# A change to a kernel

A Trainium2 kernel in Tile. Each change is traced through the code before it is run; then its result is given, and at the end why.

## The inputs

From the reference program:

~~~python
D_MODEL = 1024
BATCH = 1
SEQ = 256
DEPTH = 1
CTX_LEN = 256
GRID_W = 64
N_HEADS = 8
HEAD_DIM = 64
D_ATTN = N_HEADS * 2 * HEAD_DIM
D_HYENA = D_MODEL
SHORT_CONV = 3
FILTER_EMB = 33
FILTER_ORDER = 64
DECAY_TARGET = 1e-2
FAST_DECAY_PCT = 0.3
SLOW_DECAY_PCT = 1.5
D_FF = 2816
ROPE_THETA = 10000.0
Q_BLOCK = 128
N_MOD = 9
N_PROJ = 3 * D_HYENA + 3 * D_ATTN + 2 * D_MODEL
SPLITS = (3 * D_HYENA, 3 * D_HYENA + D_ATTN, 3 * D_HYENA + 2 * D_ATTN, 3 * D_HYENA + 3 * D_ATTN)
EPS = 1e-6
kernel_name = 'hybrid_hyena_diffattn_macaron_dit_layer'
_drawn_inputs = setup_inputs
def setup_inputs(seed: int = 0) -> dict:
    key = jax.random.key(seed)
    ks = jax.random.split(key, 32)
    f32 = jnp.float32
    def nrm(k, shape, scale):
        return jax.random.normal(k, shape, f32) * scale
    return {
        'x': nrm(ks[0], (BATCH, SEQ, D_MODEL), 1.0),
        'c': nrm(ks[1], (BATCH, D_MODEL), 1.0),
        'ctx': nrm(ks[2], (BATCH, CTX_LEN, D_MODEL), 1.0),
        'c_ctx': nrm(ks[3], (D_MODEL,), 1.0),
        'w_ada': nrm(ks[4], (DEPTH, D_MODEL, N_MOD * D_MODEL), 0.5 * D_MODEL ** -0.5),
        'b_ada': nrm(ks[5], (DEPTH, N_MOD * D_MODEL), 0.01),
        'norm_g': 1.0 + nrm(ks[6], (DEPTH, 6, D_MODEL), 0.02),
        'w_ff_in': nrm(ks[7], (DEPTH, 2, D_MODEL, 2 * D_FF), D_MODEL ** -0.5),
        'w_ff_out': nrm(ks[8], (DEPTH, 2, D_FF, D_MODEL), D_FF ** -0.5),
        'w_in': nrm(ks[9], (DEPTH, D_MODEL, N_PROJ), D_MODEL ** -0.5),
        'hy_conv_w': nrm(ks[10], (DEPTH, SHORT_CONV, 3 * D_HYENA), SHORT_CONV ** -0.5),
        'hy_conv_b': nrm(ks[11], (DEPTH, 3 * D_HYENA), 0.01),
        'filt_w1': nrm(ks[12], (DEPTH, FILTER_EMB, FILTER_ORDER), FILTER_EMB ** -0.5),
        'filt_b1': nrm(ks[13], (DEPTH, FILTER_ORDER), 0.1),
        'filt_w2': nrm(ks[14], (DEPTH, FILTER_ORDER, FILTER_ORDER), FILTER_ORDER ** -0.5),
        'filt_b2': nrm(ks[15], (DEPTH, FILTER_ORDER), 0.1),
        'filt_w3': nrm(ks[16], (DEPTH, FILTER_ORDER, FILTER_ORDER), FILTER_ORDER ** -0.5),
        'filt_b3': nrm(ks[17], (DEPTH, FILTER_ORDER), 0.1),
        'filt_w4': nrm(ks[18], (DEPTH, FILTER_ORDER, 2 * D_HYENA), FILTER_ORDER ** -0.5),
        'filt_freq': 1.0 + nrm(ks[19], (DEPTH, FILTER_ORDER), 0.01),
        'hy_bias': nrm(ks[20], (DEPTH, D_HYENA), 0.1),
        'lambda_q1': nrm(ks[21], (DEPTH, HEAD_DIM), 0.1),
        'lambda_k1': nrm(ks[22], (DEPTH, HEAD_DIM), 0.1),
        'lambda_q2': nrm(ks[23], (DEPTH, HEAD_DIM), 0.1),
        'lambda_k2': nrm(ks[24], (DEPTH, HEAD_DIM), 0.1),
        'subln_g': 1.0 + nrm(ks[25], (DEPTH, 2 * HEAD_DIM), 0.02),
        'w_hy_out': nrm(ks[26], (DEPTH, D_HYENA, D_MODEL), D_HYENA ** -0.5),
        'w_da_out': nrm(ks[27], (DEPTH, D_ATTN, D_MODEL), D_ATTN ** -0.5),
        'w_o': nrm(ks[28], (DEPTH, D_MODEL, D_MODEL), D_MODEL ** -0.5),
    }
def setup_inputs(seed=0):
    import zlib
    import numpy as np
    out = dict(_drawn_inputs(seed))
    spreads = {}
    factors = {'b_ada': 3.279,
     'norm_g': 5.021,
     'hy_conv_b': 8.0,
     'filt_b1': 7.565,
     'filt_b2': 7.394,
     'filt_b3': 5.297,
     'filt_freq': 8.0,
     'lambda_q1': 8.0,
     'lambda_k1': 8.0,
     'lambda_q2': 3.217,
     'subln_g': 8.0}
    for name, (base, spread) in spreads.items():
        noise = np.random.default_rng([zlib.crc32(name.encode()), seed]).standard_normal(out[name].shape)
        drawn = base * np.exp(spread * noise) if base else spread * noise
        out[name] = jnp.asarray(drawn.astype(out[name].dtype))
    for name, factor in factors.items():
        out[name] = (out[name] * factor).astype(out[name].dtype)
    return out
~~~

## The kernel

This version passes the check below. Parts that the changes do not touch are left out, as marked.

~~~python
import math
from contextlib import ExitStack
import numpy as np
import concourse.bass as bass
import concourse.tile as tile
from concourse import mybir
from concourse._compat import with_exitstack
F32 = mybir.dt.float32
F32R = mybir.dt.float32r
I32 = mybir.dt.int32
AF = mybir.ActivationFunctionType
ALU = mybir.AluOpType
AX = mybir.AxisListType
P = 128
D = 1024
KT = D // P
SEQ = 256
CTX = 256
T2 = SEQ + CTX
DFF = 2816
FT = DFF // P
NH = 8
EPS = 1e-6
GROUPS1 = [(0, 7), (7, 14), (14, 22)]
NE, NE2 = 3, 5
MAGIC = 12582912.0
# ... lines 27 to 29 left out
PI_BELOW = 3.1415925
NRAW, NG, NT = 4, 34, 13
WARM, WARM2, WARM3, WARM4 = 9, 2, 5, 5
NF, NF1 = 4, 2
ADA = [([0] * 3 + [2, 2, 1, 2], [1] * 8), ([3] * 5 + [4] * 2, [1] * 8), ([1] * 8, [0] * 8), ([1] * 2 + [0] * 6, [0] * 8)]
V_C, V_CC, V_NG, V_BA, V_CW, V_CB, V_HB, V_SG = 0, 8, 16, 64, 136, 208, 232, 240
V_LQ1, V_LK1, V_LQ2, V_LK2, V_FB, V_FF, V_MASK = 241, 242, 243, 244, 245, 248, 249
NV = 250
class InOrder:
    pin = True
    def __init__(self, tc, engine, always=False):
        self.tc, self.engine, self.always = tc, engine, always
    def __getattr__(self, name):
        op = getattr(self.engine, name)
        def issue(*args, **kwargs):
            r = op(*args, **kwargs)
            return self.tc.keep_in_program_order(r) if InOrder.pin or self.always else r
        return issue
@with_exitstack
def tile_layer(ctx: ExitStack, tc: tile.TileContext, A: dict, out: bass.AP):
    nc = tc.nc
    PSUM = bass.MemoryType.PSUM
    act, dve, pe = (InOrder(tc, e) for e in (nc.scalar, nc.vector, nc.tensor))
    dve_late, act_late = InOrder(tc, nc.vector, True), InOrder(tc, nc.scalar, True)
    const = ctx.enter_context(tc.tile_pool(name="const", bufs=1))
    wp = ctx.enter_context(tc.tile_pool(name="wp", bufs=3))
    gp = ctx.enter_context(tc.tile_pool(name="gp", bufs=1))
    pp = ctx.enter_context(tc.tile_pool(name="pp", bufs=8, space=PSUM))
    dram = ctx.enter_context(tc.tile_pool(name="dram", bufs=1, space=bass.MemoryType.DRAM))
    def ps(name):
        return pp.tile([P, 512], F32, tag="ps", name=name)
    def G(name, dt=F32):
        return gp.tile([P, 512], dt, tag="g", bufs=NG, name=name)
    def T(name, dt=F32):
        return gp.tile([P, 512], dt, tag="t", bufs=NT, name=name)
    def S(name, n, bufs=4):
        return gp.tile([P, n], F32, tag=f"s{n}", bufs=bufs, name=name)
    class Arr:
        def __init__(self, name, n, t, dt=F32):
            self.per, self.t, self.name, self.dt, self.tiles = 512 // t, t, name, dt, {}
        def at(self, k, t0=0, t1=None):
            i, o = k // self.per, (k % self.per) * self.t
            if i not in self.tiles:
                self.tiles[i] = G(self.name, self.dt)
            return self.tiles[i][:, o + t0:o + (self.t if t1 is None else t1)]
    vec = const.tile([P, NV], F32, name="vec")
    ident = const.tile([P, P], F32, name="ident")
    rn = const.tile([P, KT], F32, name="rn")
    sc = const.tile([P, 34], F32, name="sc")
    ch = const.tile([P, KT, 4], F32R, name="ch")
    c4 = const.tile([P, NF, 4], F32, name="c4")
    xs = const.tile([P, KT, SEQ], F32, name="xs")
    hh = const.tile([P, KT, T2], F32R, name="hh")
    hl = const.tile([P, KT, T2], F32R, name="hl")
    ones = const.tile([P, P], F32, name="ones")
    modall = const.tile([P, 2, 72], F32, name="modall")
    modx, modc = modall[:, 0, :], modall[:, 1, :]
    sel = const.tile([4, 2], F32, name="sel")
    lamc = const.tile([P, 2], F32, name="lamc")
    gsall = const.tile([P, 2, KT], F32, name="gsall")
    ssum = const.tile([P, 2 * NH], F32, name="ssum")
    ssq = const.tile([P, 184], F32, name="ssq")
    mhalf = const.tile([P, 8], F32, name="mhalf")
    rowdram = dram.tile([2, KT, P], F32, name="rowdram")
    kdram = dram.tile([P, 2, 4, 512], F32, name="kdram")
    cs = Arr("cs", KT, CTX)
    def flat(w):
        return w.rearrange("p k n -> p (k n)")
    plan = [("early", q, i) for q in range(4) for i in range(2)]
    for gi, (f0, f1) in enumerate(GROUPS1):
        for r in range(2 if gi == 2 else 1):
            plan.extend(("wi1", c, g) for c in range(max(f0, NE), f1) for g in range(2))
            plan.extend(("wo1", d, gi) for d in range(KT))
# ... lines 103 to 106 left out
    for h in range(NH):
        heads.append(("win", 24 + h))
        heads.append(("win", 32 + h))
        if h < 4:
            for d in (2 * h, 2 * h + 1):
                heads += [("win", 48 + d), ("whyo", d)]
        else:
            heads.append(("win", 56 + h - 4))
    for d in range(4, 8):
        heads += [("win", 56 + d), ("wdao", 0, d - 4)]
# ... lines 117 to 125 left out
    def source(u):
        if u[0] in ("early", "early2"):
            c0, c1 = ((0, 2), (2, NE))[u[2]]
            return A["wi1" if u[0] == "early" else "wi2"][c0:c1, :, :, 2 * u[1]:2 * u[1] + 2].rearrange("c g p k n -> p (c g) (k n)")
        if u[0] in ("wi1", "wi2"):
            return A[u[0]][u[1], u[2]]
# ... lines 132 to 141 left out
    held = [("wot", 1, 2), ("wot", 1, 3), ("wo2", 0, FT - 2), ("wo2", 1, FT - 2)]
    wt = []
    raws, ready, at = [], [], [0]
    def prefetch(upto, raw_upto):
        while len(raws) < min(raw_upto, len(plan)):
            src = source(plan[len(raws)])
            raw = wp.tile([P, 1024], F32, tag="raw", bufs=NRAW, name="raw")
            n = src.shape[1] * src.shape[2]
            nc.sync.dma_start(raw[:, :n].rearrange("p (k n) -> p k n", k=src.shape[1]), src)
            raws.append((raw, n))
        while len(ready) < min(upto, len(plan)):
            raw, n = raws[len(ready)]
            pool, bufs = (wt[0], 2) if plan[len(ready)] in held else (wp, 3)
            wh = pool.tile([P, 1024], F32R, tag="wh", bufs=bufs, name="wh")
            wl = pool.tile([P, 1024], F32R, tag="wl", bufs=bufs, name="wl")
            split(raw[:, :n], wh[:, :n], wl[:, :n])
            ready.append((wh, wl))
    def W(*u, ahead=3):
        i = at[0]
        assert plan[i] == u, (plan[i], u)
        at[0] += 1
        prefetch(i + ahead, i + 3)
        w, ready[i], raws[i] = ready[i], None, None
        return w
    side = []
    def pump(n=1):
        for _ in range(n):
            for g in list(side):
                try:
                    next(g)
                except StopIteration:
                    side.remove(g)
    def drain():
        while side:
            pump()
    def split(src, hi, lo):
        act.activation(hi, src, AF.Copy)
        dve.tensor_tensor(lo, src, hi.bitcast(F32), ALU.subtract)
    def mm3(o, ah, al, bh, bl, start, stop):
        pe.matmul(o, lhsT=ah, rhs=bh, start=start, stop=False)
        pe.matmul(o, lhsT=ah, rhs=bl, start=False, stop=False)
        pe.matmul(o, lhsT=al, rhs=bh, start=False, stop=stop)
    def quarter(q, outs, w, n, j0=0):
        for lo in range(2):
            for k in range(2):
                kk = 2 * q + k
                for j, o in enumerate(outs, j0):
                    c = slice((2 * j + k) * P, (2 * j + k + 1) * P)
                    if lo:
                        pe.matmul(o, lhsT=w[0][:, c], rhs=hl[:, kk, 0:n], start=False, stop=kk == KT - 1)
                    else:
                        pe.matmul(o, lhsT=w[0][:, c], rhs=hh[:, kk, 0:n], start=kk == 0, stop=False)
                        pe.matmul(o, lhsT=w[1][:, c], rhs=hh[:, kk, 0:n], start=False, stop=False)
    def project_pairs(o, w, pairs):
        n = len(pairs)
        for k in range(n):
            c = slice(k * P, (k + 1) * P)
            t = pairs[k].shape[1] // 2
            if k < n - 1:
                pe.matmul(o, lhsT=w[0][:, c], rhs=pairs[k], start=k == 0, stop=False)
            pe.matmul(o[:, :t], lhsT=w[1][:, c], rhs=pairs[k][:, :t], start=False, stop=False)
            if k == n - 1:
                pe.matmul(o, lhsT=w[0][:, c], rhs=pairs[k], start=False, stop=True)
    def both(o, dst):
        t = o.shape[1] // 2
        lo = T("half")[:, :t]
        act.activation(lo, o[:, t:], AF.Copy)
        dve.tensor_tensor(dst, o[:, :t], lo, ALU.add)
        return dst
    def project(o, w, moving, k0=0, k1=None):
        wh, wl = w
        n = len(moving)
        for k in range(k0, n if k1 is None else k1):
            bh, bl = moving[k]
            mm3(o, wh[:, k * P:(k + 1) * P], wl[:, k * P:(k + 1) * P], bh, bl, k == 0, k == n - 1)
    def tokens(t0, t1):
        return [(hh[:, k, t0:t1], hl[:, k, t0:t1]) for k in range(KT)]
    def arrs(ah, al):
        return [(ah.at(k), al.at(k)) for k in range(KT)]
    def rsqrt_cols(y, s, n, inv):
        m = S("rs_m", 8, 6)[:, :n]
        dve.tensor_scalar(m, s, inv, EPS, ALU.mult, ALU.add)
        nc.gpsimd.tensor_tensor(y, m, mhalf[:, 0:n], ALU.pow)
    def rsqrt_tok(s0, s1, early):
        inv = 1.0 / D
        if early:
            m0 = S("rt_m", 1, 10)
            dve.tensor_scalar(m0, s0, inv, EPS, ALU.mult, ALU.add)
            return m0
        m, y = s0, S("rt_y", 1, 10)
        dve.scalar_tensor_tensor(m, s1, inv, m, ALU.mult, ALU.add)
        nc.gpsimd.tensor_tensor(y, m, mhalf[:, 0:1], ALU.pow)
        return y
    def tok_sums(acc, t):
        st = ps("st")
        for i in range(t // P):
            pe.matmul(st[:, i:i + 1], lhsT=acc[:, i * P:(i + 1) * P], rhs=ones[:, 0:1], start=True, stop=True)
        return st[:, :t // P]
    def tok_bcast(y, n):
        bc = ps("bc")
        for i in range(n):
            pe.matmul(bc[:, i * P:(i + 1) * P], lhsT=y[:, i:i + 1].to_broadcast([P, P]), rhs=ident,
                             start=True, stop=True)
        return bc[:, :n * P]
    def rstd(acc, t):
        y = S("rs_y", 4, 6)[:, :t // P]
        rsqrt_cols(y, tok_sums(acc, t), t // P, 1.0 / D)
        return y
    def sumsq(acc, src, k, t):
        if k == 0:
            act.activation(acc, src, AF.Square)
        else:
            sq = T("sq")[:, :t]
            act.activation(sq, src, AF.Square)
            dve.tensor_tensor(acc, acc, sq, ALU.add)
    def modulated(src, rb, gs, sh, k, t0, t1):
        m = T("mod")[:, :t1 - t0]
        dve.tensor_tensor(m, src, rb, ALU.mult)
        act.activation(m, m, AF.Identity, bias=sh, scale=gs)
        split(m, hh[:, k, t0:t1], hl[:, k, t0:t1])
    def ffn_act(pg, t):
        sg = T("sg")[:, :t]
        act.activation(sg, pg[0], AF.Silu)
        dve.tensor_tensor(sg, sg, pg[1], ALU.mult)
        if t == T2:
            ah, al = G("ah", F32R), G("al", F32R)
        else:
            a = G("a", F32R)
            ah, al = a[:, :t], a[:, t:]
        split(sg, ah, al)
        return ah, al
    def ffn_in(w, c, t0, t1):
        pg = []
        for g in range(2):
            o = ps("ffi")[:, :t1 - t0]
            project(o, W(w, c, g), tokens(t0, t1))
            pg.append(o)
            if g == 0:
                pump()
        a = ffn_act(pg, t1 - t0)
        pump()
        return a
    def cols_pre(mod, norm, chunk, gs, k0=0, k1=KT):
        dve.scalar_tensor_tensor(gs[:, k0:k1], mod[:, (chunk + 1) * 8 + k0:(chunk + 1) * 8 + k1], 1.0,
                                       vec[:, V_NG + 8 * norm + k0:V_NG + 8 * norm + k1], ALU.add, ALU.mult)
        return gs
    def cols_post(mod, norm, chunk, half):
        hg = S("hg", 8, 6)
        dve.scalar_tensor_tensor(hg, mod[:, chunk * 8:(chunk + 1) * 8], half,
                                       vec[:, V_NG + 8 * norm:V_NG + 8 * norm + 8], ALU.mult, ALU.mult)
        return hg
# ... lines 293 to 296 left out
    for i in range(4):
        for k in range(2 * i, 2 * i + 2):
            cs.at(k)
        if i == 1:
            nc.sync.dma_start(ident, A["ident"])
        nc.sync.dma_start(xs[:, 2 * i:2 * i + 2], A["xc"][:, 2 * i:2 * i + 2, 0:SEQ])
        nc.sync.dma_start(cs.tiles[i].rearrange("p (k t) -> p k t", k=2), A["xc"][:, 2 * i:2 * i + 2, SEQ:T2])
    nc.sync.dma_start(sel, A["sel"])
    araw = {}
    def ada_load(q):
        for k in range(KT):
            araw[q, k] = G("araw")
            nc.sync.dma_start(araw[q, k], A["wada01"][q, :, k])
# ... lines 310 to 313 left out
    for r in range(2):
        s = sc[:, 8 * r:8 * r + 8]
        act.activation(ch[:, :, r], s, AF.Copy)
        dve.tensor_tensor(ch[:, :, 2 + r], s, ch[:, :, r].bitcast(F32), ALU.subtract)
        act.activation(c4[:, :, r], s[:, 0:NF], AF.Copy)
    s1 = ExitStack()
    fp = s1.enter_context(tc.tile_pool(name="fp", bufs=1))
    cb2 = [fp.tile([P, D], F32, name=f"cb{r}") for r in range(2)]
    def keep_warm(n):
        o = ps("warm")
        for _ in range(n):
            pe.matmul(o[:, 0:P], lhsT=ones, rhs=ones, start=True, stop=True)
    keep_warm(WARM)
    def fsin(dst, src, i):
        a, kk = T("fa")[0:64, 0:SEQ], T("fk")[0:64, 0:SEQ]
        dve.tensor_scalar(a, src, vec[0:64, V_FB + i:V_FB + i + 1], vec[0:64, V_FF:V_FF + 1], ALU.add, ALU.mult)
        dve.tensor_scalar(kk, a, 1.0 / (2 * math.pi), MAGIC, ALU.mult, ALU.add)
        dve.tensor_scalar(kk, kk, -MAGIC, None, ALU.add)
        for cc in (TWO_PI_1, TWO_PI_2, TWO_PI_3):
            dve.scalar_tensor_tensor(a, kk, -cc, a, ALU.mult, ALU.add)
        dve.tensor_scalar(a, a, PI_BELOW, -PI_BELOW, ALU.min, ALU.max)
        act.activation(dst, a, AF.Sin)
    def butterfly(w, eo, name):
        ev = T("ev")
        act.activation(ev, eo[0], AF.Copy)
        for j in range(2):
            v = T(name)
            if j == 0:
                dve.tensor_tensor(v, ev, eo[1], ALU.add)
            elif w == 0:
                dve.tensor_tensor(v, ev, eo[1], ALU.subtract)
            else:
                dve.tensor_tensor(v, eo[1], ev, ALU.subtract)
            yield 2 * w + j, v
    def filters():
# ... lines 349 to 368 left out
        h3 = T("h3", F32R)[:, 0:SEQ]
        act.activation(h3[0:64, :], hcur, AF.Copy)
        dve.tensor_tensor(h3[64:P, :], hcur, h3[0:64, :].bitcast(F32), ALU.subtract)
        w4 = [(G("w4h", F32R), G("w4l", F32R)) for _ in range(4)]
# ... lines 373 to 381 left out
        for cb in range(2):
            pd = []
            for tt in range(2):
                hf, hb = T("hf"), T("hb")
                for z, dst in ((0, hf), (1, hb)):
                    o = ps("fo")
                    r = slice(tt * P, (tt + 1) * P)
                    pe.matmul(o, lhsT=h3[:, r], rhs=w4[2 * z + cb][0], start=True, stop=False)
                    pe.matmul(o, lhsT=h3[:, r], rhs=w4[2 * z + cb][1], start=False, stop=True)
                    mk = vec[:, V_MASK:V_MASK + 1] if (z == 1 and tt == 0) else 1.0
                    dve.scalar_tensor_tensor(dst, o, mk, decay[2 * tt + cb], ALU.mult, ALU.mult)
                parts = []
                for op in (ALU.add, ALU.subtract):
# ... lines 395 to 397 left out
                    split(v, vh, vl)
                    parts.append((vh, vl))
                pd.append(parts)
                act.activation(hf, hf, AF.Abs)
                act.activation(hb, hb, AF.Abs)
                if tt == 0:
                    ab = T("ab")
                    dve.tensor_tensor(ab, hf, hb, ALU.add)
                else:
                    dve.tensor_tensor(ab, ab, hf, ALU.add)
                    dve.tensor_tensor(ab, ab, hb, ALU.add)
# ... lines 409 to 427 left out
    def bcast_c(r):
        for half in range(2):
            o = ps("cbc")
            for j in range(4):
                k = 8 * r + 4 * half + j
                pe.matmul(o[:, j * P:(j + 1) * P], lhsT=sc[:, k:k + 1].to_broadcast([P, P]), rhs=ident,
                          start=True, stop=True)
            act.activation(cb2[r][:, half * 512:(half + 1) * 512], o, AF.Copy)
    bcast_c(0)
    bcast_c(1)
    keep_warm(WARM2)
    arow, xr = {}, {}
    def ada_row(q):
        n = 4
        row = T("row")
        act.activation(row[0:n, :], arow[q][0:n, :], AF.Copy)
        arow[q] = row[0:n, :]
    def ada_split(q, k0=0):
        for k in range(k0, KT):
            ah, al = G("ah", F32R), G("al", F32R)
            split(araw[q, k], ah, al)
            araw[q, k] = ah, al
    def ada_quarter(q, k0=0):
        if k0 == 0 and q not in arow:
            arow[q] = ps("arow")
        for k in range(k0, KT):
            for i in range(2):
                pe.matmul(arow[q][0:4, :], lhsT=ch[:, k, :], rhs=araw[q, k][i], start=k == 0 and i == 0,
                          stop=k == KT - 1 and i == 1)
    def ada_raw(q, n):
        if q not in arow:
            arow[q] = ps("arow")
        for k in range(n):
            pe.matmul(arow[q][0:4, :], lhsT=c4[:, k, :], rhs=araw[q, k], start=k == 0, stop=False)
    def normed(q, rb):
        for k in (2 * q, 2 * q + 1):
            xr[k] = T("xr")
            dve.tensor_tensor(xr[k][:, 0:SEQ], xs[:, k, :], rb[:, 0:SEQ], ALU.mult)
            dve.tensor_tensor(xr[k][:, SEQ:T2], cs.at(k), rb[:, SEQ:T2], ALU.mult)
    def ada_cols(q):
# ... lines 468 to 480 left out
        for k in (k0, k0 + 1):
            for r in range(2):
                t = slice(r * SEQ, (r + 1) * SEQ)
                sh, gs = modall[:, r, k:k + 1], gsall[:, r, k:k + 1]
                if k == k0 and r == 1:
                    dve.tensor_scalar(hh[:, k, t], xr[k][:, t], gs, sh, ALU.mult, ALU.add)
                else:
                    act.activation(hh[:, k, t], xr[k][:, t], AF.Identity, bias=sh, scale=gs)
            for r in range(2):
# ... lines 490 to 493 left out
    arow[0] = ps("arow")
    pe.matmul(arow[0][0:4, :], lhsT=c4[:, 0, :], rhs=araw[0, 0], start=True, stop=False)
    y = rstd(acc, T2)
    for k in range(1, NF):
        pe.matmul(arow[0][0:4, :], lhsT=c4[:, k, :], rhs=araw[0, k], start=False, stop=False)
    ada_split(0, NF)
    bc = tok_bcast(y, 4)
# ... lines 501 to 505 left out
    rb = T("rb")
    act.activation(rb, bc, AF.Copy)
    ada_cols(0)
    ada_raw(1, NF1)
    pg = [ps("ffi") for _ in range(2 * NE)]
    acts = []
    for q in range(4):
        w = W("early", q, 0, ahead=2)
        if q < 3:
            ada_split(q + 1, NF1 if q == 0 else 0)
        if q < 2:
            ada_load(q + 2)
        n = 4 if q == 0 else 3
        quarter(q, pg[0:n], w, T2)
        w2 = W("early", q, 1, ahead=2)
        if q < 3:
            ada_quarter(q + 1, NF1 if q == 0 else 0)
            ada_row(q + 1)
            normed(q + 1, rb)
        if n == 3:
            quarter(q, pg[3:4], w, T2, 3)
        else:
            quarter(q, pg[4:5], w2, T2)
        if q < 3:
            ada_cols(q + 1)
        quarter(q, pg[n + 1:], w2, T2, n - 3)
    for c in range(NE):
        acts.append(ffn_act(pg[2 * c:2 * c + 2], T2))
    InOrder.pin = False
    side.append(filters())
    def ada(i):
        w = fp.tile([P, D], F32, tag="adaw", bufs=2, name="adaw")
        nc.sync.dma_start(w, A["wadaT"][i])
        junk = fp.tile([P, D], F32, tag="junk", bufs=1, name="junk")
        col = 16 + i
        for r, mod in ((0, modx), (1, modc)):
            if r == 0 or col < 40:
                dve_late.tensor_tensor_reduce(junk, w, cb2[r], 1.0, 0.0, ALU.mult, ALU.add, mod[:, col:col + 1])
# ... lines 544 to 556 left out
        for _ in range(wait):
            yield
        y = rstd(acc2, t)
        for _ in range(5):
# ... lines 561 to 568 left out
    def some_ada(n):
        nonlocal nada
        for i in range(nada, min(nada + n, 56)):
            ada(i)
        nada = min(nada + n, 56)
    def ffn1_out(gi, acts, d, t0, t1):
        o = ps("ffo")[:, :t1 - t0]
        project(o, W("wo1", d, gi), [(ah, al) for ah, al in acts])
        return o
    for gi, (f0, f1) in enumerate(GROUPS1[:2]):
        for c in range(max(f0, NE), f1):
            acts.append(ffn_in("wi1", c, 0, T2))
            some_ada(ADA[gi][0][c - f0])
        for d in range(KT):
            o = ffn1_out(gi, acts, d, 0, T2)
            if gi == 0:
                act.activation(hsb.at(d), o, AF.Copy)
            else:
                dve.tensor_tensor(hsb.at(d), o, hsb.at(d), ALU.add)
            pump()
# ... lines 589 to 595 left out
    for (t0, t1, mod, xat) in ((0, SEQ, modx, lambda d: xs[:, d, :]), (SEQ, T2, modc, cs.at)):
# ... lines 597 to 599 left out
        acts = []
        gi = 2 if t0 == 0 else 3
        for c in range(f0, f1):
            acts.append(ffn_in("wi1", c, t0, t1))
            some_ada(ADA[gi][0][c - f0])
        for d in range(KT):
# ... lines 606 to 611 left out
        drain()
        side.append(boundary(t0, t1, xat, acc1, hg, gs, mod[:, 24:32],
                             lambda d, t0=t0, t1=t1: hsb.at(d, t0, t1), wait=2))
    some_ada(56)
    dve_late.tensor_tensor(modx[:, 40:72], modx[:, 40:72], vec[:, V_BA + 40:V_BA + 72], ALU.add)
    s1.close()
    def proj_tile(m, t0, t1, name):
        o = ps(name)[:, :t1 - t0]
        project(o, W("win", m), tokens(t0, t1))
        return o
    s2 = ExitStack()
    mp = s2.enter_context(tc.tile_pool(name="mp", bufs=1))
    dfh = mp.tile([P, 4, P], F32R, name="dfh")
    dfl = mp.tile([P, 4, P], F32R, name="dfl")
    dh = mp.tile([P, 4, SEQ], F32R, name="dh")
    dl = mp.tile([P, 4, SEQ], F32R, name="dl")
    def conv(o, m, z):
        w = [vec[:, V_CW + 24 * j + m:V_CW + 24 * j + m + 1] for j in range(3)]
        act.activation(z, o, AF.Identity, bias=vec[:, V_CB + m:V_CB + m + 1], scale=w[1])
        dve.scalar_tensor_tensor(z[:, 1:SEQ], o[:, 0:SEQ - 1], w[0], z[:, 1:SEQ], ALU.mult, ALU.add)
        dve.scalar_tensor_tensor(z[:, 0:SEQ - 1], o[:, 1:SEQ], w[2], z[:, 0:SEQ - 1], ALU.mult, ALU.add)
        return z
    yhh, yhl = Arr("yhh", KT, SEQ, F32R), Arr("yhl", KT, SEQ, F32R)
    u, z0s = Arr("u", KT, SEQ), Arr("z0", KT, SEQ)
    def dft_consts():
        raw = T("craw")
        nc.sync.dma_start(raw, A["dft"])
        split(raw, flat(dfh), flat(dfl))
        for i in range(2):
            raw = T("craw")
            nc.sync.dma_start(raw, flat(A["idft"][:, 2 * i:2 * i + 2, :]))
            split(raw, flat(dh[:, 2 * i:2 * i + 2, :]), flat(dl[:, 2 * i:2 * i + 2, :]))
            yield
    def long_conv(cb):
# ... lines 646 to 649 left out
        for tt in range(2):
# ... lines 651 to 654 left out
            split(o, a, b)
            uhl.append((a, b))
        yield
        us, yf = {}, []
# ... lines 659 to 664 left out
        for c, s, op in ((0, 2, ALU.subtract), (2, 0, ALU.add), (1, 3, ALU.subtract), (3, 1, ALU.add)):
# ... lines 666 to 671 left out
            split(ta, a, b)
            yf.append((a, b))
            yield
            yield
            yield
        yf = [yf[0], yf[2], yf[1], yf[3]]
        for j in range(4):
# ... lines 679 to 683 left out
            y = T("y")[:, :SEQ]
            act.activation(y, u.at(chn), AF.Copy, scale=vec[:, V_HB + chn:V_HB + chn + 1])
            dve.scalar_tensor_tensor(y, o, rn[:, chn:chn + 1], y, ALU.mult, ALU.add)
            dve.tensor_tensor(y, y, z0s.at(chn), ALU.mult)
            split(y, yhh.at(chn), yhl.at(chn))
            yield
    for chn in range(KT):
# ... lines 691 to 694 left out
        pump()
    side.append(dft_consts())
    for chn in range(KT):
        conv(proj_tile(chn, 0, SEQ, "px0"), chn, z0s.at(chn))
# ... lines 699 to 708 left out
    for q in range(2):
        os_ = [ps("pva") for _ in range(4)]
        for k2 in range(4):
# ... lines 712 to 717 left out
            if k2 == 0:
                drain()
                side.append(long_conv(q))
            else:
                pump(3)
        for tt in range(4):
# ... lines 724 to 727 left out
    ap = s3.enter_context(tc.tile_pool(name="ap", bufs=2))
    rope = ap.tile([P, 2, SEQ], F32, tag="rope", bufs=1, name="rope")
    nc.sync.dma_start(rope, A["rope"])
    swap = [(i + 16) % 32 for i in range(32)]
    def rotate(o, dst):
        ra = T("ra")[:, :SEQ]
        dve.stream_shuffle(ra, o, swap)
        dve.tensor_tensor(ra, ra, rope[:, 1, :], ALU.mult)
        dve.tensor_tensor(dst, o, rope[:, 0, :], ALU.mult)
        dve.tensor_tensor(dst, dst, ra, ALU.add)
    odh, odl, osb = Arr("odh", NH, SEQ, F32R), Arr("odl", NH, SEQ, F32R), Arr("osb", NH, SEQ)
    thd, mhy = Arr("thd", KT, SEQ), Arr("mhy", KT, SEQ)
    def attend(h, qq, kk, kl):
        ps_, es, sms = [], [], []
        for qt in range(2):
            sm = S("sm", 6, 6)
            ss = [ps("sc") for _ in range(2)]
            for m in range(2):
                c0 = m * SEQ + qt * P
                pe.matmul(ss[m], lhsT=qq[:, c0:c0 + P], rhs=kk[m], start=True, stop=False)
            for m in range(2):
                r, c0 = slice(64 * m, 64 * m + 64), m * SEQ + qt * P
                pe.matmul(ss[m], lhsT=qq[r, c0:c0 + P], rhs=kl[r, :], start=False, stop=True)
            for m in range(2):
                s_ = ss[m]
                dve.tensor_reduce(sm[:, m:m + 1], s_, axis=AX.X, op=ALU.max, negate=True)
                e = T("e")
                act.activation(e, s_, AF.Exp, bias=sm[:, m:m + 1], accum_out=sm[:, 2 + m:3 + m])
                es.append(e)
            dve.reciprocal(sm[:, 4:6], sm[:, 2:4])
            e0, e1 = es[2 * qt:]
            dve.tensor_tensor(sm[:, 5:6], sm[:, 5:6], lamc[:, 1:2], ALU.mult)
            act.activation(e1, e1, AF.Copy, scale=sm[:, 5:6])
            dve.scalar_tensor_tensor(e0, e0, sm[:, 4:5], e1, ALU.mult, ALU.add)
            yield
        yield
        pts = [ps("pt"), ps("pt")]
        for kt in range(4):
            for qt in range(2):
                c0 = (kt % 2) * SEQ + qt * P
                pe.transpose(pts[kt // 2][:, c0:c0 + P], es[2 * qt][:, kt * P:(kt + 1) * P], ident)
        pt = []
        for i in range(2):
            pth = ap.tile([P, T2], F32R, name="pth")
            ptl = ap.tile([P, T2], F32R, name="ptl")
            split(pts[i], pth, ptl)
            pt.append((pth, ptl))
        yield
        o = ps("po")[:, :SEQ]
        for kt in range(4):
            pth, ptl = pt[kt // 2]
            k = kt % 2
            c0 = (h % 4) * P
            mm3(o, vh.at(2 * kt + h // 4, c0, c0 + P), vl.at(2 * kt + h // 4, c0, c0 + P),
                pth[:, k * SEQ:(k + 1) * SEQ], ptl[:, k * SEQ:(k + 1) * SEQ], kt == 0, kt == 3)
        osq = T("osq")[:, :SEQ]
        act.activation(osb.at(h), o, AF.Copy)
        act.activation(osq, o, AF.Square)
        yield
        dve.tensor_copy(ssum[:, 2 * h:2 * h + 2], tok_sums(osq, SEQ))
        if h % 4 != 3:
            return
        yb = S("oy", 8, 6)
        rsqrt_cols(yb, ssum[:, 2 * h - 6:2 * h + 2], 8, 1.0 / P)
        yield
        yield
        for i in range(4):
            hi = h - 3 + i
            bc = tok_bcast(yb[:, 2 * i:2 * i + 2], 2)
            dve.scalar_tensor_tensor(osb.at(hi), osb.at(hi), lamc[:, 0:1], bc, ALU.mult, ALU.mult)
            split(osb.at(hi), odh.at(hi), odl.at(hi))
    def later(n, g):
        for _ in range(n):
            yield
            yield
            yield
        yield from g
    def gate_hy(d):
        th = T("th")[:, :SEQ]
        act.activation(th, proj_tile(48 + d, 0, SEQ, "pgh"), AF.Tanh, scale=0.5)
        pump()
        o = ps("yhy")[:, :SEQ]
        project(o, W("whyo", d), arrs(yhh, yhl))
        dve.scalar_tensor_tensor(mhy.at(d), th, 1.0, o, ALU.add, ALU.mult)
        pump()
    def gate_da(d):
        act.activation(thd.at(d), proj_tile(56 + d, 0, SEQ, "pgd"), AF.Tanh, scale=0.5)
        pump()
    for h in range(NH):
        qk = T("qk")
        q, kr = qk[:, 0:SEQ], qk[:, SEQ:T2]
        rotate(proj_tile(24 + h, 0, SEQ, "pq"), q)
        qq = ap.tile([P, T2], F32R, name="qq")
        kk = [ap.tile([P, T2], F32R, name=f"kk{m}") for m in range(2)]
        rows = [slice(64 * m, 64 * m + 64) for m in range(2)]
        for m in range(2):
            c = slice(m * SEQ, (m + 1) * SEQ)
            act.activation(qq[rows[m], c], q[rows[m], :], AF.Copy, scale=0.125)
            dve.scalar_tensor_tensor(qq[rows[1 - m], c], q[rows[m], :], 0.125, qq[rows[m], c].bitcast(F32),
                                     ALU.mult, ALU.subtract)
        kp = proj_tile(32 + h, 0, T2, "pk")
        kl = ap.tile([P, T2], F32R, name="kl")
        rotate(kp[:, 0:SEQ], kr)
        kh = ap.tile([P, T2], F32R, tag="kh", bufs=1, name="kh")
        split(kp[:, SEQ:T2], kh[:, SEQ:T2], kl[:, SEQ:T2])
        split(kr, kh[:, 0:SEQ], kl[:, 0:SEQ])
        for m in range(2):
            for r in rows:
                nc.scalar.dma_start(kk[m][r, :].bitcast(F32), kh[rows[m], :].bitcast(F32))
        pump()
        if h < 4:
            for d in (2 * h, 2 * h + 1):
                gate_hy(d)
                if d == 2 * h:
                    side.append(later(3 if h == 0 else 0, attend(h, qq, kk, kl)))
        else:
            gate_da(h - 4)
            side.append(attend(h, qq, kk, kl))
    def da_out(half, i):
        w = W("wdao", half, i)
        o = ps("yda")
        for j in range(2):
            for k in range(4):
                c, kk = slice((4 * j + k) * P, (4 * j + k + 1) * P), 4 * half + k
                mm3(o[:, j * SEQ:(j + 1) * SEQ], w[0][:, c], w[1][:, c], odh.at(kk), odl.at(kk), k == 0, k == 3)
        for j in range(2):
            d = 2 * i + j
            g = T("mg")[:, :SEQ]
            dve.scalar_tensor_tensor(g, thd.at(d), 1.0, o[:, j * SEQ:(j + 1) * SEQ], ALU.add, ALU.mult)
            dve.tensor_tensor(mhy.at(d), g, mhy.at(d), ALU.add)
    for d in range(4, 8):
        gate_da(d)
        da_out(0, d - 4)
        pump()
    drain()
    gs6 = cols_pre(modx, 4, 6, S("gs6", 8, 6))
    mgb, hgb = [G("mgb") for _ in range(2)], [G("hgb") for _ in range(2)]
    xtok = [G("xtok") for _ in range(4)]
    TS = SEQ + 2
    def token_rows():
        for i in range(4):
            half, tt = i // 2, i % 2
            o = ps("xt")
            for j in range(4):
                pe.transpose(o[:, j * P:(j + 1) * P], xs[:, 4 * half + j, tt * P:(tt + 1) * P], ident)
            act.activation(xtok[i], o, AF.Copy)
            yield
    def factor_rows(i, col, rows):
        o = ps("rows")
        pe.transpose(o[0:KT, 0:P], col, ident)
        r = T("row")[0:KT, 0:P]
        act.activation(r, o[0:KT, 0:P], AF.Copy)
        nc.scalar.dma_start(rowdram[i], r)
        flat_row = rowdram[i].rearrange("k p -> (k p)")
        for half in range(2):
            nc.sync.dma_start(rows[half], flat_row[half * 512:(half + 1) * 512].partition_broadcast(P))
    factor_rows(0, cols_post(modx, 3, 5, 1.0), mgb)
    factor_rows(1, cols_post(modx, 5, 8, 0.5), hgb)
    side.append(token_rows())
    mgh, mgl = Arr("mgh", KT, SEQ, F32R), Arr("mgl", KT, SEQ, F32R)
    for i in range(4):
        da_out(1, i)
        for d in (2 * i, 2 * i + 1):
            act.activation(mgh.at(d), mhy.at(d), AF.Copy, scale=0.5)
            dve.scalar_tensor_tensor(mgl.at(d), mhy.at(d), 0.5, mgh.at(d).bitcast(F32), ALU.mult, ALU.subtract)
            pump()
    for i in range(2):
        sh = modx[:, 48:56]
        act.activation(hh[:, :, SEQ + i], sh, AF.Copy)
        dve.tensor_tensor(hl[:, :, SEQ + i], sh, hh[:, :, SEQ + i].bitcast(F32), ALU.subtract)
    drain()
    s3.close()
    wt.append(ctx.enter_context(tc.tile_pool(name="wt", bufs=1)))
    def token_units(os_, w, half, k2, tt, acts):
        wh, wl = w
        for k in range(2):
            ah, al = acts[2 * k2 + k]
            r, c = slice(tt * P, (tt + 1) * P), slice(k * 512, (k + 1) * 512)
            mm3(os_[half, tt], ah[:, r], al[:, r], wh[:, c], wl[:, c], 2 * k2 + k == 0, 2 * k2 + k == len(acts) - 1)
    def squares(o, s):
        act.activation(T("sq"), o, AF.Square, accum_out=s)
    def times_rows(o, rows):
        r = G("rowed")
        dve.tensor_tensor(r, o, rows, ALU.mult)
        return r
    def add_scaled(x_, r, y):
        dve.scalar_tensor_tensor(x_, r, y, x_, ALU.mult, ALU.add)
    InOrder.pin = True
    os_ = {}
    mg = arrs(mgh, mgl)
    ym, s0 = {}, {}
    for half in range(2):
        for tt in range(2):
            os_[half, tt] = ps("yo")
        if half == 1:
            break
        for k2 in range(4):
            w = W("wot", half, k2)
            for tt in range(2):
                token_units(os_, w, half, k2, tt, mg)
        for tt in range(2):
            squares(os_[0, tt], ssq[:, tt:tt + 1])
            ym[0, tt] = times_rows(os_[0, tt], mgb[0])
            s0[tt] = rsqrt_tok(ssq[:, tt:tt + 1], None, True)
    w2 = [W("wot", 1, k2, ahead=2 if k2 == 3 else 3) for k2 in range(4)]
    xT = [ps("xT") for _ in range(4)]
    for tt in range(2):
        for k2 in range(4):
            token_units(os_, w2[k2], 1, k2, tt, mg)
    def turn(tt, k):
        c0 = (k % 2) * SEQ + tt * P
        pe.transpose(xT[k // 2][:, c0:c0 + P], xtok[2 * (k // 4) + tt][:, (k % 4) * P:(k % 4 + 1) * P], ident)
    squares(os_[1, 0], ssq[:, 2:3])
    ym[1, 0] = times_rows(os_[1, 0], mgb[1])
    y3 = rsqrt_tok(s0[0], ssq[:, 2:3], False)
    for half in range(2):
        add_scaled(xtok[2 * half], ym[half, 0], y3)
    for half in range(2):
        squares(xtok[2 * half], ssq[:, 4 + 2 * half:5 + 2 * half])
    for k in range(KT):
        turn(0, k)
    prefetch(at[0] + 2, at[0] + 2)
    keep_warm(WARM4)
    squares(os_[1, 1], ssq[:, 3:4])
    y3 = rsqrt_tok(s0[1], ssq[:, 3:4], False)
    for c in (slice(0, 256), slice(256, 512)):
        add_scaled(xtok[1][:, c], ym[0, 1][:, c], y3)
    ym[1, 1] = times_rows(os_[1, 1], mgb[1])
    def next_input(k):
        o = xT[k // 2][:, (k % 2) * SEQ:(k % 2 + 1) * SEQ]
        act.activation(hh[:, k, 0:SEQ], o, AF.Copy, scale=gs6[:, k:k + 1])
        dve.scalar_tensor_tensor(hl[:, k, 0:SEQ], o, gs6[:, k:k + 1], hh[:, k, 0:SEQ].bitcast(F32),
                                 ALU.mult, ALU.subtract)
    xc = [G("xc") for _ in range(4)]
    xn = [G("xn", F32R) for _ in range(KT)]
    def renormed(k):
        m = T("mod")[:, :SEQ]
        dve.tensor_tensor(m, xc[k // 2][:, (k % 2) * SEQ:(k % 2 + 1) * SEQ], rb4, ALU.mult)
        act.activation(m, m, AF.Identity, bias=modx[:, 48 + k:49 + k], scale=gs6[:, k:k + 1])
        split(m, xn[k][:, :SEQ], xn[k][:, SEQ:])
    def ffn2_act(pg):
        cc = S("cc", 2)
        t = T("tgu")
        for g in range(2):
            dve.tensor_copy(cc[:, g:g + 1], pg[g][:, SEQ:SEQ + 1])
            dve.tensor_tensor(t[:, g * SEQ:(g + 1) * SEQ], pg[g][:, 0:SEQ], rb4, ALU.mult)
        sg = T("sg")[:, :SEQ]
        act.activation(sg, t[:, 0:SEQ], AF.Silu, bias=cc[:, 0:1])
        dve.scalar_tensor_tensor(sg, t[:, SEQ:T2], cc[:, 1:2], sg, ALU.add, ALU.mult)
        a = G("a", F32R)
        split(sg, a[:, :SEQ], a[:, SEQ:])
        return a[:, :SEQ], a[:, SEQ:]
    pg = []
    acts = []
    turn(1, 0)
    turn(1, 1)
    for q in range(4):
        next_input(2 * q)
        next_input(2 * q + 1)
        if q == 0:
            add_scaled(xtok[3], ym[1, 1], y3)
        for i in range(2):
            w = W("early2", q, i)
            if i == 0:
                act.activation(xc[q], xT[q], AF.Copy)
            if q == 0:
                pg.extend(ps("ffi")[:, :TS] for _ in range(2 * NE - 4 if i else 4))
            quarter(q, pg[4 * i:4 * i + 4], w, TS)
            if i == 0 and q < 3:
                turn(1, 2 * q + 2)
                turn(1, 2 * q + 3)
        InOrder.pin = False
        if q == 1:
            for i in (1, 3):
                squares(xtok[i], ssq[:, 4 + i:5 + i])
            s4, y4 = S("rs_y", 4, 6)[:, 0:2], S("rs_y", 4, 6)[:, 0:2]
            dve.tensor_tensor(s4, ssq[:, 4:6], ssq[:, 6:8], ALU.add)
            rsqrt_cols(y4, s4, 2, 1.0 / D)
    rb4 = T("rb4")[:, :SEQ]
    act.activation(rb4, tok_bcast(y4, 2), AF.Copy)
    for c in range(NE):
        acts.append(ffn2_act(pg[2 * c:2 * c + 2]))
    ho = {}
    def ffn2_in(c):
        pg = []
        if c >= NE2:
            for g in range(2):
                pg.append(ps("ffi"))
                project_pairs(pg[g], W("wi2", c, g), xn)
            t = T("tgu")
            sg = T("sg")[:, :SEQ]
            act.activation(sg, both(pg[0], t[:, :SEQ]), AF.Silu)
            dve.tensor_tensor(sg, both(pg[1], t[:, SEQ:]), sg, ALU.mult)
            a = G("a", F32R)
            split(sg, a[:, :SEQ], a[:, SEQ:])
            return a[:, :SEQ], a[:, SEQ:]
        for g in range(2):
            o = ps("ffi")[:, :TS]
            project(o, W("wi2", c, g), tokens(0, TS))
            pg.append(o)
            for k in range(4 * (c - NE) + 2 * g, 4 * (c - NE) + 2 * g + 2):
                renormed(k)
        return ffn2_act(pg)
    def ffn2_out(w, half, tt, f):
        for j in range(2):
            ah, al = acts[f + j]
            r, c = slice(tt * P, (tt + 1) * P), slice(j * 512, (j + 1) * 512)
            mm3(ho[half, tt], ah[:, r], al[:, r], w[0][:, c], w[1][:, c], f + j == 0, f + j == FT - 1)
    for c in range(NE, FT):
        acts.append(ffn2_in(c))
        if c % 2 == 1 and c < FT - 1:
            for half in range(2):
                w = W("wo2", half, c - 3)
                for tt in range(2):
                    if c == NE:
                        ho[half, tt] = ps("ho")
                    ffn2_out(w, half, tt, c - 3)
    InOrder.pin = True
    last = [[W("wo2", half, f) for half in range(2)] for f in (FT - 4, FT - 2)]
    hm = {}
    for half in range(2):
        ffn2_out(last[0][half], half, 0, FT - 4)
    ffn2_out(last[0][0], 0, 1, FT - 4)
    y5 = None
    def finish(tt, half, c0=0, c1=512):
        x_ = xtok[2 * half + tt][:, c0:c1]
        add_scaled(x_, hm[tt, half][:, c0:c1], y5)
        nc.sync.dma_start(out[tt * P:(tt + 1) * P, half * 512 + c0:half * 512 + c1], x_)
    for tt in range(2):
        for half in range(2):
            if tt == 1 and half == 1:
                ffn2_out(last[0][1], 1, 1, FT - 4)
            ffn2_out(last[1][half], half, tt, FT - 2)
            s = ssq[:, 8 + 2 * tt + half:9 + 2 * tt + half]
            squares(ho[half, tt], s)
            if half == 0:
                mh = rsqrt_tok(s, None, True)
            else:
                y5 = rsqrt_tok(mh, s, False)
            hm[tt, half] = times_rows(ho[half, tt], hgb[half])
        finish(tt, 0)
        if tt == 0:
            finish(0, 1)
    finish(1, 1, 0, 256)
    finish(1, 1, 256, 512)
def _tables():
    f8, f4 = np.float64, np.float32
    L = SEQ
    t = np.linspace(0.0, 1.0, L, dtype=f4)
    bands = 16
    w = (f4(2.0 * math.pi) * np.arange(L, dtype=f4) / f4(L))[:, None]
    f = np.linspace(1e-4, bands - 1, bands, dtype=f4)[None, :]
    fw = f * w
    z = np.concatenate([t[:, None], np.cos(fw), -np.sin(fw)], axis=-1).astype(f4)
    fz = np.zeros((64, L), f4)
    fz[:33] = z.T
    deltas = np.linspace(math.log(1e-2) / 1.5, math.log(1e-2) / 0.3, D, dtype=f4)
    decay = np.exp(-t[:, None] * np.abs(deltas)).astype(f4)
    decay = decay.reshape(P, 2, D)
    fz = np.concatenate([fz[:, 0::2], fz[:, 1::2]], axis=1)
    tt = np.arange(L)
    fq, half = 2 * np.arange(P) + 1, np.pi / (2 * L)
    ang = half * ((2 * np.arange(P)[:, None, None] + np.arange(2)[None, :, None]) * fq % (4 * L)).astype(f8)
    dft = np.concatenate([np.cos(ang), -np.sin(ang)], axis=1).reshape(P, 4 * P)
    ang = half * (np.stack([fq, 2 * L - fq], axis=1)[:, :, None] * tt % (4 * L)).astype(f8)
    idft = np.concatenate([np.cos(ang), -np.sin(ang)], axis=1) / L
    inv = f4(10000.0) ** (-np.arange(0, 32, 2, dtype=f4) / f4(32))
    r, col = np.meshgrid(np.arange(L // 64), np.arange(64), indexing="ij")
    pos = np.stack([r.reshape(-1), col.reshape(-1)]).astype(f4)
    a = (pos[:, None, :] * inv[None, :, None]).astype(f4).astype(f8)
    ct = np.broadcast_to(np.cos(a)[None, :, None], (2, 2, 2, 16, L)).reshape(P, L)
    sg = np.array([-1.0, 1.0])[None, None, :, None, None]
    stb = (np.broadcast_to(np.sin(a)[None, :, None], (2, 2, 2, 16, L)) * sg).reshape(P, L)
    rope = np.stack([ct, stb], axis=1)
    sel = np.array([[1, 0], [0, 1], [1, 0], [0, 1]])
    return {k: np.ascontiguousarray(v, dtype=f4) for k, v in dict(
        fz=fz, decay=decay, dft=dft, idft=idft, rope=rope, sel=sel, ident=np.eye(P)).items()}
def _pack(i):
    def cols(v):
        return np.asarray(v).reshape(-1, P).T
    def pad(v):
        v = np.asarray(v).reshape(-1)
        o = np.zeros((P, 1), v.dtype)
        o[:v.size, 0] = v
        return o
    a = {k: np.asarray(v) for k, v in i.items()}
    o = _tables()
    mask = np.ones((P, 1), np.float32)
    mask[0] = 0.0
    o["vec"] = np.concatenate([
        cols(a["c"]), cols(a["c_ctx"]), cols(a["norm_g"]), cols(a["b_ada"]), cols(a["hy_conv_w"]),
        cols(a["hy_conv_b"]), cols(a["hy_bias"]), cols(a["subln_g"]),
        pad(a["lambda_q1"]), pad(a["lambda_k1"]), pad(a["lambda_q2"]), pad(a["lambda_k2"]),
        pad(a["filt_b1"]), pad(a["filt_b2"]), pad(a["filt_b3"]), pad(a["filt_freq"]), mask], axis=1)
    assert o["vec"].shape == (P, NV)
    o["xc"] = np.concatenate([a["x"][0].T, a["ctx"][0].T], axis=1).reshape(KT, P, T2).transpose(1, 0, 2)
    wa = a["w_ada"][0]
    o["wada01"] = wa[:, :2 * D].reshape(KT, P, 2, 4, 256).transpose(3, 1, 0, 2, 4).reshape(4, P, KT, 512)
    o["wadaT"] = wa[:, 2 * D:].T.reshape(56, P, D)
    for n in range(2):
        o[f"wi{n + 1}"] = a["w_ff_in"][0, n].reshape(KT, P, 2, FT, P).transpose(3, 2, 1, 0, 4)
    o["wo1"] = a["w_ff_out"][0, 0].reshape(FT, P, KT, P).transpose(2, 1, 0, 3)
    o["wo2"] = a["w_ff_out"][0, 1].reshape(FT, P, 2, 512).transpose(2, 1, 0, 3)
    wi = a["w_in"][0]
    o["win"] = wi.reshape(KT, P, 64, P).transpose(2, 1, 0, 3)
    o["winv"] = wi[:, 5 * D:6 * D].reshape(KT, P, 2, 512).transpose(2, 1, 0, 3)
    o["wot"] = a["w_o"][0].reshape(KT, P, 2, 512).transpose(2, 1, 0, 3)
    o["whyo"] = a["w_hy_out"][0].reshape(KT, P, KT, P).transpose(2, 1, 0, 3)
    o["wdao"] = a["w_da_out"][0].reshape(2, 4, P, KT, P).transpose(0, 2, 3, 1, 4).reshape(2, P, 4 * KT, P)
    fw1 = np.zeros((64, 64), np.float32)
    fw1[:33] = a["filt_w1"][0]
    o["fzw"] = np.concatenate([o.pop("fz"), fw1, a["filt_w2"][0], a["filt_w3"][0]], axis=1)
    o["fw4"] = a["filt_w4"][0]
    return {k: np.ascontiguousarray(v) for k, v in o.items()}
def kernel(**inputs):
    import concourse.bacc as bacc
    from concourse.bass_utils import run_bass_kernel_spmd
    nc = bacc.Bacc("TRN2", target_bir_lowering=False, num_devices=1)
    packed = _pack(inputs)
    arrays, args = {}, {}
    for name, a in packed.items():
        arrays[f"in_{name}_dram"] = a
        args[name] = nc.dram_tensor(f"in_{name}_dram", a.shape, mybir.dt.from_np(a.dtype), kind="ExternalInput").ap()
    out = nc.dram_tensor("out_0_dram", (SEQ, D), F32, kind="ExternalOutput").ap()
    with tile.TileContext(nc) as tc:
        tile_layer(tc, args, out)
    r = run_bass_kernel_spmd(nc, [arrays], core_ids=[0])
    return np.asarray(r.results[0]["out_0_dram"])[None]
~~~

## The check

Each version is built for the chip and then run in the instruction-level simulator with its race detector on. The run must end, and the outputs must be finite and agree with the reference within bounds. A version can fail by a data race, a semaphore race, a deadlock, NaN or inf, wrong values, a read of memory that it has not written, or a refusal by the build. The simulator fills memory that was never written with NaN and refuses most reads of bytes that still belong to an earlier tile. Tile gives a tile its slot at its first write; tiles of one tag take their slots in the order in which the code first writes them, while other ready work may be reordered; a deadlock over slots is found when the kernel is built.

## Change 1, to the kernel above

~~~diff
--- before.py
+++ after.py
@@ -979,13 +979,15 @@
         return a[:, :SEQ], a[:, SEQ:]
     pg = []
     acts = []
-    turn(1, 0)
-    turn(1, 1)
+    for k in range(4):
+        turn(1, k)
+    next_input(0)
+    next_input(1)
+    add_scaled(xtok[3], ym[1, 1], y3)
     for q in range(4):
-        next_input(2 * q)
-        next_input(2 * q + 1)
-        if q == 0:
-            add_scaled(xtok[3], ym[1, 1], y3)
+        if q < 3:
+            next_input(2 * q + 2)
+            next_input(2 * q + 3)
         for i in range(2):
             w = W("early2", q, i)
             if i == 0:
@@ -993,16 +995,16 @@
             if q == 0:
                 pg.extend(ps("ffi")[:, :TS] for _ in range(2 * NE - 4 if i else 4))
             quarter(q, pg[4 * i:4 * i + 4], w, TS)
-            if i == 0 and q < 3:
-                turn(1, 2 * q + 2)
-                turn(1, 2 * q + 3)
-        InOrder.pin = False
+            if i == 0 and q < 2:
+                turn(1, 2 * q + 4)
+                turn(1, 2 * q + 5)
         if q == 1:
             for i in (1, 3):
                 squares(xtok[i], ssq[:, 4 + i:5 + i])
             s4, y4 = S("rs_y", 4, 6)[:, 0:2], S("rs_y", 4, 6)[:, 0:2]
             dve.tensor_tensor(s4, ssq[:, 4:6], ssq[:, 6:8], ALU.add)
             rsqrt_cols(y4, s4, 2, 1.0 / D)
+    InOrder.pin = False
     rb4 = T("rb4")[:, :SEQ]
     act.activation(rb4, tok_bcast(y4, 2), AF.Copy)
     for c in range(NE):
~~~

### Trace

1. The diff, hunk by hunk.
 - Before the loop: `turn(1, 0..3)` now all run first. They write `xT[0]`, `xT[1]` (PSUM, tag "ps", `bufs=8`). Then come `next_input(0)`, `next_input(1)` (writing `hh`, `hl` columns 0:256 of k=0,1) and `add_scaled(xtok[3], ...)`.
 - Loop head: `next_input(2q+2)`, `next_input(2q+3)` for q<3, one trip earlier than before.
 - Loop middle: `turn(1, 2q+4)`, `turn(1, 2q+5)` for q<2, on `xT[2]`, `xT[3]`.
 - Loop tail: `InOrder.pin = False` leaves the loop, so ACT, DVE and PE stay in program order through q=1, 2, 3 and the q==1 statistics.

2. Does each moved transpose have its source? `turn(tt, k)` reads `xtok[2 * (k // 4) + tt]`. For tt=1, k=0..3 this is `xtok[1]`, which the two-slice loop `add_scaled(xtok[1][:, c], ym[0, 1][:, c], y3)` completes earlier in the code. For k=4..7 it is `xtok[3]`, updated by the `add_scaled` now above the loop. The first turns of it (k=4, 5) come at q=0 after the first `quarter`. The operands and their memories are unchanged. Closed by that order.

3. Does each `next_input` follow its turns? `next_input(k)` reads both token halves of `xT[k // 2]`. Before the loop, k=0,1 follow turns 0,1. At q=0, k=2,3 follow turns 2,3. At q=1, k=4,5 follow the turns issued in q=0. At q=2, k=6,7 follow the turns issued in q=1. At q=3 there is no call. `quarter(q)` reads `hh` at kk=2q and 2q+1, written by then: q=3 needs k=6,7, written at q=2. The columns SEQ and SEQ+1 within TS=258 were written before `s3.close()`. Data flow is complete on every trip.

4. How many PSUM slots do the loop's tiles need? `xT` has 4 tiles. With NE=3, `pg` receives 4 tiles at q=0, i=0 and `2 * NE - 4` = 2 at q=0, i=1, so 6. Together that is 10 against 8 slots. Earlier "yo" and "warm" tiles must also have left: their last uses are `squares` and `times_rows` on `os_` and the warm matmuls, all before the loop. So `xT[0..3]` plus `pg[0..3]` fill all 8 slots at q=0, i=0. `pg[4]` and `pg[5]` each need an `xT` slot back.

5. When do the `xT` tiles become free? The last reader of `xT[0]` is `act.activation(xc[q], xT[q], AF.Copy)` at q=0, i=0, ahead of `quarter(0, pg[4:6], ...)` in the code. That serves `pg[4]`. For `pg[5]` the next candidate is `xT[1]`, whose last reader is the same line at q=1, i=0. `xT[2]` and `xT[3]` are read last at q=2 and q=3. Moving `next_input(2)` and `next_input(3)` into q=0 does not release `xT[1]`, because the `xc[1]` copy remains. So `quarter(0, i=1)` on PE, at its first matmul into `pg[5]`, waits for an ACT instruction that the code writes one trip later. Question: can ACT reach that copy while PE stands there?

6. What precedes `xc[1]` on ACT? At q=1, i=0 the code calls `w = W("early2", q, i)` before the copy. Number the units a=(0,0), a+1=(0,1), a+2=(1,0), a+3=(1,1), a+4=(2,0); the assertion in `W` fixes this order. `prefetch(i + ahead, ...)` with `ahead=3` fills `ready` up to index i+2:
 - `W(a)` splits through a+2.
 - `W(a+1)` splits through a+3.
 - `W(a+2)` splits through a+4.
 Each split begins with `act.activation(hi, src, AF.Copy)` into a "wh" tile. No early2 unit is in `held`, so these come from `wp` with `bufs=3`.

7. The weight slots by hand. After `W(a)`, the three "wh" slots hold a, a+1, a+2. Unit a+3 takes the slot of a, freed once `quarter(0, pg[0:4])` has run; those four PSUM tiles fit, so this is met. Unit a+4 must take the slot of a+1, since a+2 and a+3 are still to be read. Unit a+1 is read by `quarter(0, pg[4:6], w, TS)`, whose matmuls into `pg[5]` use `w[0]` and `w[1]`. So a+1 is released only after `pg[5]` has its PSUM slot and the quarter has finished. The "wl" tag has the same count.

8. Joining steps 5 to 7:
 - PE's `pg[5]` matmul waits for the release of `xT[1]`.
 - That release waits for ACT's `xc[1]` copy.
 - With `InOrder.pin` True, ACT issues the hi copy of unit a+4 before `xc[1]`.
 - The hi copy of a+4 waits for the "wh" slot of a+1.
 - That slot waits for the quarter that holds the `pg[5]` matmul.
 The cycle is closed. Could a different slot break it? All eight PSUM slots are `xT[1..3]`, `pg[0..3]` and `pg[4]`; the `pg[0..3]` tiles live until `ffn2_act` after the loop. No ninth slot exists. The Trainium skill agrees that ScalarE's queue is strict FIFO, so a blocked activation also holds those behind it once the order is fixed.

9. Why does the earlier version escape? There `InOrder.pin = False` executed at the end of q=0, so the q=1 copies went through `issue` without `keep_in_program_order`. The scheduler could place `next_input(2)`, `next_input(3)` and `xc[1]` ahead of the blocked split, since turns 2 and 3 had already been issued on PE before the second quarter. That freed `xT[1]`, then `pg[5]`, then unit a+1. The difference lies exactly in the moved line.

10. Remaining places. `squares(xtok[i], ...)` and the q==1 statistics read `xtok[1]` and `xtok[3]`, both updated before the loop. `rb4` and the tiles after the loop are unchanged in content, and `pin` is False before the `filters`-style reordering of later work is wanted. No new race or unwritten read appears.

11. Weighing: values and operands hold everywhere, but the cycle of step 8 needs only printed lines, fixed slot counts (8 PSUM, 3 "wh") and the pinned order, so it occurs on any schedule that honours the pin. The forecast is a slot deadlock, expected to be found when the kernel is built.

Verdict before the run: it deadlocks (chance of passing: 4 in 100).

### Result

The version deadlocked.

~~~text
DeadlockException: Deadlock detected!
Tile ffi_8705 (needed by I-8708, InstMatmult from kernel.py::45) is waiting for a slot of tag 'ps' of pool 'pp' (bufs=8); all of that tag's slots are held by ffi_8668, ffi_8669, ffi_8670, ffi_8671, ffi_8704, xT_8545, xT_8546, xT_8547.
Tile wh_8724 (needed by I-8726, InstActivation from kernel.py::45) is waiting for a slot of tag 'wh' (without tag= or offset=, a tile's tag is its name) of pool 'wp' (bufs=3); all of that tag's slots are held by wh_8617, wh_8663, wh_8700.
Tile raw_8836 (needed by I-8837, InstDMACopy from kernel.py::150) is waiting for a slot of tag 'raw' (without tag= or offset=, a tile's tag is its name) of pool 'wp' (bufs=4); all of that tag's slots are held by raw_8722, raw_8755, raw_8787, raw_8818.
If the tiles on a line above must be live at the same time, raise bufs= for their tag or give some of them another tag.
  line 1154, in kernel: with tile.TileContext(nc) as tc:
~~~

## Trying a fix

Step 8 found it: `ffi_8705` is `pg[5]`, awaiting `xT_8545`; `wh_8724` is unit a+4, awaiting `wh_8617` of a+1; `raw_8836` is the backlog behind them. Moving `InOrder.pin = False` fixed this order. The repair puts the `xc[q]` copy ahead of `W`.

~~~diff
--- before.py
+++ after.py
@@ -990,7 +990,7 @@
             next_input(2 * q + 3)
         for i in range(2):
-            w = W("early2", q, i)
             if i == 0:
                 act.activation(xc[q], xT[q], AF.Copy)
+            w = W("early2", q, i)
             if q == 0:
                 pg.extend(ps("ffi")[:, :TS] for _ in range(2 * NE - 4 if i else 4))
~~~

The copy of `xT[1]` now precedes the split of a+4, and its turns precede the blocked second quarter. It frees a PSUM slot for `pg[5]`, that quarter frees a+1, and a+4 follows. Later trips need no further PSUM slot until `bc`, which can take that of `xT[2]`. No tile or byte is added. What remains is a second deadlock hidden in the longer pinned stretch; the printed order shows none, so passing is likely. Chance of passing: 90 in 100.

The patched version passed the check.

The run confirms that the moved copy breaks the wait and that no other deadlock stands behind it; the patched version was not run on a chip. The patch cures the fault with the earlier turns, earlier `next_input` calls and longer pin all kept. It swaps one fixed order for another: on pinned ACT, the hi copy that `W("early2", q, 0)` issues now follows the `xc[q]` copy instead of preceding it.

## Why change 1 failed

A pinned instruction that releases a slot has to stand ahead of every instruction pinned on the same engine whose own slot depends on the work waiting for that release. The rule follows from the section on the check, where a tile takes its slot at its first write, and from `keep_in_program_order` in the code. Before the change, `InOrder.pin` was already False when q=1 began, so the scheduler was free to place the `xc[1]` copy ahead of the split.

On a chip. The build stops while the instructions are being ordered, so no program exists and nothing reaches a chip.

The trace in hindsight. The forecast was right, and steps 5 to 8 decided it. The slot counts recounted there, ten `ps` tiles against 8 and three `wh` slots, agree with the message, which also settles step 8's question of whether another slot was free. Step 9 explains the earlier version's escape by the `issue` wrapper; its pass agrees with that, and so does the patched version's, where the same copy comes before the split with the pin still set.

To carry over. When a change keeps program order pinned over a longer stretch, list for each full pool tag the last reader that releases its next slot, and check whether that reader now stands behind an instruction that itself waits for a slot freed by the blocked work.
